# A change to a kernel

A Trainium2 kernel in raw Bass. Each change is traced through the code before it is run; then its result is given, and at the end why.

## The inputs

From the reference program:

~~~python
D_MODEL = 1024
BATCH = 1
SEQ = 1024
DEPTH = 1
DEC_BATCH = 8
DEC_SEQ = 4
PAST_LEN = 8192
PAGE_SIZE = 128
MIX_WIDTH = D_MODEL
POOL_WIDTH = MIX_WIDTH // 2
CONV_WIDTH = MIX_WIDTH - POOL_WIDTH
POOL_WINDOWS = (2, 4, 8, 16)
N_POOL_GROUPS = len(POOL_WINDOWS)
POOL_GROUP = POOL_WIDTH // N_POOL_GROUPS
POOL_STATE = max(POOL_WINDOWS) - 1
CONV_KERNEL = 31
CONV_STATE = CONV_KERNEL - 1
N_IN = POOL_WIDTH + 2 * CONV_WIDTH
PEER_HEADS = 8
PEER_KEY_DIM = 256
PEER_HALF = PEER_KEY_DIM // 2
N_KEYS = 128
N_EXPERTS = N_KEYS * N_KEYS
PEER_TOPK = 16
PEER_BLOCK = 128
N_MOD = 6
EPS = 1e-6
kernel_name = 'hybrid_pool_conformer_peer_adaln_step'
_drawn_inputs = setup_inputs
def setup_inputs(seed: int = 0) -> dict:
    key = jax.random.key(seed)
    ks = jax.random.split(key, 24)
    f32 = jnp.float32
    nrm = lambda k, shp, s: (jax.random.normal(k, shp, f32) * s).astype(f32)
    D = D_MODEL
    return {
        'x_prompt': nrm(ks[0], (BATCH, SEQ, D), 1.0),
        'x_sample': nrm(ks[1], (DEC_BATCH, DEC_SEQ, D), 1.0),
        'state_pool': nrm(ks[2], (DEPTH, DEC_BATCH, POOL_STATE, POOL_WIDTH), 1.0),
        'state_conv': nrm(ks[3], (DEPTH, DEC_BATCH, CONV_STATE, CONV_WIDTH), 0.5),
        'c_prompt': nrm(ks[4], (BATCH, D), 1.0),
        'c_sample': nrm(ks[5], (DEC_BATCH, D), 1.0),
        'w_ada': nrm(ks[6], (DEPTH, D, N_MOD * D), 0.5 * D ** -0.5),
        'b_ada': nrm(ks[7], (DEPTH, N_MOD * D), 0.02),
        'g_norm1': 1.0 + nrm(ks[8], (DEPTH, D), 0.05),
        'g_norm2': 1.0 + nrm(ks[9], (DEPTH, D), 0.05),
        'w_in': nrm(ks[10], (DEPTH, D, N_IN), D ** -0.5),
        'b_in': nrm(ks[11], (DEPTH, N_IN), 0.02),
        'w_pool': nrm(ks[12], (DEPTH, N_POOL_GROUPS, POOL_GROUP, POOL_GROUP), POOL_GROUP ** -0.5),
        'pool_scale': 1.0 + nrm(ks[13], (DEPTH, POOL_WIDTH), 0.1),
        'conv_w': nrm(ks[14], (DEPTH, CONV_KERNEL, 1, CONV_WIDTH), CONV_KERNEL ** -0.5),
        'conv_b': nrm(ks[15], (DEPTH, CONV_WIDTH), 0.02),
        'ln_g': 1.0 + nrm(ks[16], (DEPTH, CONV_WIDTH), 0.05),
        'ln_b': nrm(ks[17], (DEPTH, CONV_WIDTH), 0.02),
        'w_out': nrm(ks[18], (DEPTH, MIX_WIDTH, D), MIX_WIDTH ** -0.5),
        'b_out': nrm(ks[19], (DEPTH, D), 0.02),
        'w_query': nrm(ks[20], (DEPTH, D, PEER_HEADS * PEER_KEY_DIM), D ** -0.5),
        'sub_keys': nrm(ks[21], (DEPTH, PEER_HEADS, 2, N_KEYS, PEER_HALF), PEER_HALF ** -0.5),
        'u_table': nrm(ks[22], (DEPTH, N_EXPERTS, D), D ** -0.5),
        'v_table': nrm(ks[23], (DEPTH, N_EXPERTS, D), PEER_HEADS ** -0.5),
        'g_final': 1.0 + nrm(jax.random.fold_in(key, 99), (D,), 0.05),
    }
def setup_inputs(seed=0):
    import zlib
    import numpy as np
    out = dict(_drawn_inputs(seed))
    spreads = {}
    factors = {'g_norm2': 4.178,
     'b_in': 2.816,
     'pool_scale': 2.735,
     'conv_b': 8.0,
     'ln_g': 6.482,
     'ln_b': 21.447,
     'b_out': 6.887}
    for name, (base, spread) in spreads.items():
        noise = np.random.default_rng([zlib.crc32(name.encode()), seed]).standard_normal(out[name].shape)
        drawn = base * np.exp(spread * noise) if base else spread * noise
        out[name] = __import__('jax').numpy.asarray(drawn.astype(out[name].dtype))
    for name, factor in factors.items():
        out[name] = (out[name] * factor).astype(out[name].dtype)
    return out
~~~

## The kernel

This version passes the check below. Parts that the changes do not touch are left out, as marked.

~~~python
from contextlib import ExitStack
import concourse.bass as bass
from concourse import mybir
F32 = mybir.dt.float32
U32 = mybir.dt.uint32
ALU = mybir.AluOpType
ACT = mybir.ActivationFunctionType
AX = mybir.AxisListType.X
P = 128
D = 1024
KC = D // P
T = 1024
NB = T // P
NS = 8
TS = 4
S = NS * TS
# ... lines 17 to 26 left out
K = 16
NKEY = 128
HALF = 512
CH = 4
NCH = P // CH
NSG = S // 4
PARTS = 4
PK = H * K // PARTS
# ... lines 35 to 38 left out
LAST = NB - 1
SB = NB
GROUPS = [[0, 1], [2, 3, 4], [5, 6, 7, SB]]
NG = len(GROUPS)
GROUP_OF = {b: g for g, bs in enumerate(GROUPS) for b in bs}
PASSES = [[bs[i:i + 2] for i in range(0, len(bs), 2)] for bs in GROUPS]
ROOM = [None, 4.8, 4.4]
MAXP = 3 * P
MAXN = MAXP + S
W_IN, W_OUT, W_Q = (2, 1, 0), (0, 1), (0, 1, 2, 3)
HK = KC // 2
def group_tiles(g):
    out = [("in", g, m, h) for m in range(3) for h in range(2)]
    out += [("out", g, n, i, h) for n in range(len(PASSES[g])) for i in range(2) for h in range(2)]
    return out + [("q", g, q, h) for q in range(PARTS) for h in range(2)]
HEAD = [t for t in group_tiles(0) if t[0] == "in"]
TAIL = [t for t in group_tiles(0) if t[0] != "in"]
TILES = [("ada", n, h) for n in range(4) for h in range(2)] + HEAD + [("ada", n, h) for n in range(4, 10) for h in range(2)]
TILES += TAIL + [("ada", n, h) for n in (10, 11) for h in range(2)]
FIRST = len(TILES)
# ... lines 59 to 62 left out
TILE_NO = {t: i for i, t in enumerate(TILES)}
PLACE += [i % 2 for i in range(len(TILES) - FIRST)]
NTH = [sum(1 for j in range(i) if PLACE[j] == PLACE[i]) for i in range(len(TILES))]
BEFORE = [max([j for j in range(i) if PLACE[j] == PLACE[i]], default=None) for i in range(len(TILES))]
OUT_NO = {t: i for i, t in enumerate(t for t in TILES if t[0] == "out")}
# ... lines 68 to 78 stand in the diff
    out = []
    for part in range(PARTS):
        bs = GROUPS[g]
        out += [("q", part, b, 0) for b in bs] + [("q", part, bs[0], 1)]
        for a, b in zip(bs, bs[1:]):
# ... lines 84 to 94 stand in the diff
    return out + [("gap", 1), ("exp", *todo[-1]), ("turn", b), ("gap", 1), ("nrm", *todo[-1]), ("gap", 1), ("turned", b)]
def mixer_steps(g):
    bs = GROUPS[g]
    out = [("state",), ("gap", 1)] if SB in bs else []
    for i, b in enumerate(bs):
        out += [("xn", b)] + ([("gap", 2)] if i else []) + [("x", a) for a in bs[i - 1:i]]
    out += [("gap", 1), ("x", bs[-1])]
    out += [("gap", 2)] if SB in bs else []
# ... lines 103 to 106 left out
    for n, bl in enumerate(PASSES[g]):
        out += [("out", b, n, i, h) for i in range(2) for h in range(2) for b in bl]
        for b in bl:
            out += [("gap", 1 if b != SB else 3), ("add", b)]
        for b in bl:
            if b != SB:
                out += [("gap", 1), ("norm", b)]
        out += [("gap", 2)] + [("turn2", b) for b in bl if b != SB]
        if SB in bl:
            out += [("gap", 3), ("norm", SB), ("gap", 2), ("turn2", SB)]
    return out
COST = {"state": 3, "x": 1.5, "mean": 2.7, "var": 2.7, "out": 3.6, "turn2": 2, "q": 3.8, "s": 1.2, "state_out": 2}
COST_BLOCK = {"in": 0.88, "conv": 1.77, "pool": 0.45}
def lay_out():
    slots = [[] for _ in range((NB + 1) * NCH)]
    load = [0] * len(slots)
    scored = {}
    def cost(i):
        if i[0] in COST_BLOCK:
            return COST_BLOCK[i[0]] * sum(rows(b) for b in GROUPS[i[1]]) / P
        return COST.get(i[0], 0)
    def fill(items, at, room):
        last = at
        for i in items:
# ... lines 131 to 143 stand in the diff
        at, last = float(s0), s0
        for i in items:
# ... lines 146 to 153 stand in the diff
                at += max(s1 - at, 1) / n
                n -= 1
    at = 5
    for g in range(1, NG):
        steps = mixer_steps(g) + [("gap", 1)] + query_steps(g)
        if SB in GROUPS[g]:
            steps += [("state_out", s) for s in range(4)]
        at = fill(steps, at, ROOM[g])
    spread(top_steps([(part, 0) for part in range(1, PARTS)]), 0, 18)
    slots[5] += [("exp", 0, 0), ("nrm", 0, 0)]
    for b in range(1, NB):
        spread(top_steps([(part, b) for part in range(PARTS)]), 18 + 30 * (b - 1), 18 + 30 * b)
    spread(top_steps([(part, SB) for part in range(PARTS)]), 18 + 30 * LAST, NB * NCH - 3)
    return slots
def build(nc, x_prompt, x_sample, state_pool, state_conv, c_prompt, c_sample, w_ada, b_ada, g_norm1, g_norm2,
          w_in, b_in, w_pool, pool_scale, conv_w, conv_b, ln_g, ln_b, w_out, b_out, w_query, sub_keys,
# ... lines 170 to 176 stand in the diff
            return ctx.enter_context(nc.sbuf_tensor(name, shape, dt))
        def sem(name):
            return ctx.enter_context(nc.semaphore(name))
        ps = [ctx.enter_context(nc.psum_tensor(f"bank{i}", [P, HALF], F32)) for i in range(8)]
# ... lines 181 to 188 left out
        iota = sb("iota", [P, K])
# ... lines 190 to 194 left out
        keyt = sb("keyt", [P, 2 * H, NKEY])
# ... lines 196 to 208 left out
        h2t.append(hbuf[:, 3 * D:3 * D + KC * S].rearrange("p (k t) -> p k t", k=KC))
        st_out = hbuf[0:S, 0:4 * GW].rearrange("p (s n) -> p s n", s=4)
        new_rows = hbuf[:, 4 * GW:4 * GW + 2 * G * S].rearrange("p (a g t) -> p a g t", a=2, g=G)
        BX = PS - 1
# ... lines 213 to 227 left out
        h2 = sb("h2", [P, 2, D])
        y = sb("y", [P, D])
        scratch = sb("scratch", [P, D])
# ... lines 231 to 237 stand in the diff
        sv = sb("sv", [P, 4, K])
        si = sb("si", [P, 4, K], U32)
        sif = sb("sif", [P, 4, K])
        fpos = sb("fpos", [P, 2, K], U32)
        fhalf = sb("fhalf", [P, 2, 2 * K], U32)
        fhalff = sb("fhalff", [P, 2, 2 * K])
        keyno = sb("keyno", [P, 2, 2, K])
        fv = sb("fv", [P, 2, K])
        fsum = sb("fsum", [P, 2])
        gate = sb("gate", [P, RING, H, K])
        eidf = sb("eidf", [P, 3, H * K])
        eid = sb("eid", [P, RING, H * K], U32)
        eids = sb("eids", [P, PK], U32)
        eidt = sb("eidt", [P, RING, P], U32)
        dot = sb("dot", [P, 2, H * K])
        act_w = sb("act_w", [P, H * K])
# ... lines 254 to 263 left out
        more += [s_mem[:, :, :, :].rearrange("p s a m -> p s (a m)")]
# ... lines 265 to 267 left out
        s0 = v_ring[:, 4:6, :].rearrange("p a (b c k) -> p (a b) c k", b=2, k=P)
# ... lines 269 to 294 left out
        c_in, par_in, wp_in, key_in, bada_in, g2_in, gfin_in = (
            sem(n) for n in ("c_in", "par_in", "wp_in", "key_in", "bada_in", "g2_in", "gfin_in"))
        w_at = [sem(f"w_at{i}") for i in range(len(places))]
        xr_in = [sem(f"xr_in{i}") for i in range(2)]
        bout0_in, gt1_in, mod2_in = (sem(n) for n in ("bout0_in", "gt1_in", "mod2_in"))
        bout_in, gt1s_in, mod2s_in, gt2_in, h2_in, y_in = (
            sem(n) for n in ("bout_in", "gt1s_in", "mod2s_in", "gt2_in", "h2_in", "y_in"))
        u_in = [sem(f"u_in{i}") for i in range(NU)]
        v_in = [sem(f"v_in{i}") for i in range(NV)]
        mod_stored = [sem(f"mod_stored{i}") for i in range(2)]
# ... lines 305 to 312 stand in the diff
        mod_ps, mod_taken, modt_ps, modt_ready = (sem(n) for n in ("mod_ps", "mod_taken", "modt_ps", "modt_ready"))
        bada_zero, x_zero = sem("bada_zero"), sem("x_zero")
        xss, xstd, xn_ready, xt_ps, xt_taken, xs_ready = (
            sem(n) for n in ("xss", "xstd", "xn_ready", "xt_ps", "xt_taken", "xs_ready"))
        proj_ps, sig_ready, glu_done, hp_ready = (sem(n) for n in ("proj_ps", "sig_ready", "glu_done", "hp_ready"))
        diag_ready, diag_used, conv_taken, box_ready, pool_ps, pool_taken, head_ready = (
            sem(n) for n in ("diag_ready", "diag_used", "conv_taken", "box_ready", "pool_ps", "pool_taken", "head_ready"))
        mean_ps, xc_ready, sq_ready, var_ps, lnstd_ready, yn_ready, cm_ready = (
            sem(n) for n in ("mean_ps", "xc_ready", "sq_ready", "var_ps", "lnstd_ready", "yn_ready", "cm_ready"))
# ... lines 322 to 329 stand in the diff
        steps = lay_out()
        DVE_LAG = 1
# ... lines 332 to 338 stand in the diff
            i = GROUPS[GROUP_OF[b]].index(b)
            return i * P, rows(b)
        def h2_cols(b):
            return h2t[3] if b == SB else h2t[GROUPS[GROUP_OF[b]].index(b)]
# ... lines 343 to 350 left out
        def tile_used(i):
            t = TILES[i]
            if t[0] == "ada":
# ... lines 354 to 356 left out
            if t[0] == "out":
                b = PASSES[t[1]][t[2]][-1]
                return (mix_ps, b + 1) if t[3] and t[4] else (out_used, OUT_NO[t] // 4 * 3 + 2 * t[3] + t[4] + 1)
            return (q_ps, SCORE_NO[t[2], GROUPS[t[1]][-1]] + 1) if t[3] else (q_used, Q_NO[t] // 2 + 1)
        def projected_at(g, m, c):
            return 2 * G * (3 * g + m) + G + c + 1
        XUSE = []
        for bs in GROUPS:
# ... lines 365 to 371 stand in the diff
                if kind == "state":
                    transfers[s_] += [("xr", XNO["state", i] + 2) for i in range(2)]
                elif kind == "x":
                    transfers[s_].append(("xr", XNO["x", step[1]] + 2))
                elif kind == "in" and step[2:] == (2, 1, G - 1):
                    transfers[s_].append(("bout", step[1]))
                elif kind == "add":
                    transfers[s_ + 1].append(("x1", step[1]))
                    if step[1] == LAST:
                        transfers[s_ + 1].append(("gt1",))
                elif kind == "norm":
                    transfers[s_ + 2].append(("h2", step[1]))
                    if step[1] == LAST:
# ... lines 385 to 407 stand in the diff
                w, n = w_in, W_IN[t[2]]
            else:
                w, n = {"ada": w_ada, "out": w_out, "q": w_query}[t[0]], t[-2]
            h = t[-1] * HK * P
            return w[0, h:h + HK * P, n * HALF:(n + 1) * HALF].rearrange("(k p) n -> p k n", p=P)
        def tile_after(*t):
            i = TILE_NO[t]
            return next((j for j in range(i + 1, len(TILES)) if PLACE[j] == PLACE[i]), None)
        V_LAST, U_ALL = LAST * P + CH * (NSG + 2), NB * P + NSG * CH
# ... lines 417 to 423 left out
        def mod_row(eng, out, n, r, count, ready):
            src = mod_dram[2 * n:2 * n + 2].rearrange("n (j q) c -> q n j c", q=S)[r]
            eng.dma_start(out.rearrange("p (n j c) -> p n j c", n=2, j=4), src.unsqueeze(0).broadcast_to([count, 2, 4, P])).then_inc(ready, 16)
# ... lines 427 to 433 left out
        def _(sp):
# ... lines 435 to 438 left out
            def xr_load(i):
                use, b = XUSE[i]
                if i >= 2:
                    was, a = XUSE[i - 2]
                    if was == "state":
                        sp.wait_ge(zs_ps, 1)
                    elif was == "x":
# ... lines 446 to 474 left out
            def h2_load(p):
                sp.wait_ge(h2_stored[p % 2], 16 * (p // 2))
                sp.wait_ge(u_free, P * (p - 1))
# ... lines 478 to 493 stand in the diff
            def y_store(b):
                sp.wait_ge(y_ready, b + 1)
                sp.dma_start(y_prompt[0, b * P:(b + 1) * P, :], y[:, :]).then_inc(y_stored, 16)
# ... lines 497 to 518 left out
            def last_modulations():
# ... lines 520 to 522 left out
                sp.dma_start(gfin, g_final.rearrange("(a d) -> a d", a=1).broadcast_to([P, D])).then_inc(gfin_in, 16)
# ... lines 524 to 530 left out
            for j in range(4):
                sp.dma_start(bada[j * S:j * S + NR], b_ada[0].rearrange("(n j c) -> j n c", j=4, c=P)[j].unsqueeze(0).broadcast_to([NR, 12, P])
# ... lines 533 to 541 left out
            for i in range(4, FIRST + 2):
                if i == TILE_NO["ada", 4, 1]:
                    sp.wait_ge(par_ps, 1)
                tile(i)
                if i == TILE_NO["in", 0, 0, 0]:
                    sp.dma_start(wpn[:, :, :], w_pool[0].rearrange("g c d -> c g d")).then_inc(wp_in, 16)
                elif i == TILE_NO["in", 0, 1, 0]:
                    for j in range(4):
                        sp.dma_start(g2q[j * S:j * S + NR], g_norm2[0].rearrange("(i j c) -> j i c", i=2, j=4)[j].unsqueeze(0).broadcast_to([NR, 2, P])
# ... lines 551 to 553 left out
                elif i == TILE_NO["out", 0, 0, 0, 1]:
                    xr_load(2)
                    xr_load(3)
                elif i == TILE_NO["q", 0, 2, 1]:
                    x1_store(0)
# ... lines 559 to 574 stand in the diff
                for t in todo:
                    if t[0] == "xr":
                        xr_load(t[1])
                    elif t[0] == "bout":
                        bout_load(t[1])
                    elif t[0] == "x1":
# ... lines 581 to 590 stand in the diff
                        sample_gt1()
                    elif t[0] == "mod2":
                        sample_mod2()
                    elif t[0] == "mod":
                        last_modulations()
                p = s // NCH
                if s % NCH == NCH - 2 and 0 < p < NB:
                    h2_load(p + 1)
                if s % NCH == 3 and p >= 2:
                    y_store(p - 2)
                    y_load(p - 1)
            y_store(LAST)
            sp.wait_ge(x1_stored[SB % 2], 16 * (SB // 2 + 1))
# ... lines 604 to 613 left out
        def _(pool):
# ... lines 615 to 629 left out
            for g, w in enumerate(WIN):
# ... lines 631 to 665 left out
            def u_fetch(b, k):
                n = b * P + k
                if k % PK == 0:
                    if b < NB:
                        pool.wait_ge(found, TOP_NO[k // PK, b] + 1)
# ... lines 671 to 709 left out
        def _(act):
# ... lines 711 to 755 left out
            def pooled(g, c):
                act.wait_ge(pool_ps, g * G + c + 1)
                np = prompt_cols(g)
                last = act.activation(mixt[:, c, 0:np], ps[4 + c % 2][:, 0:np], ACT.Copy, scale=psc[:, c:c + 1])
                if all_cols(g) > np:
                    last = act.activation(mixt[:, c, np:np + S], ps[7][:, P + c * S:P + (c + 1) * S], ACT.Copy, scale=psc[:, c:c + 1])
# ... lines 762 to 778 left out
            def h2_columns(b):
                act.wait_ge(h2_ps, b + 1)
                for h in range(2 if b < NB else 0):
                    last = act.activation(h2_cols(b)[:, 4 * h:4 * h + 4, :], ps[pair(b)[h]][:, :].rearrange("p (a t) -> p a t", a=4), ACT.Copy)
                if b == SB:
                    last = act.activation(h2_cols(b), ps[pair(b)[0]][:, 0:KC * S].rearrange("p (k t) -> p k t", k=KC), ACT.Copy)
                last.then_inc(h2t_ready, 1)
            def query(part, b):
                i, n = SCORE_NO[part, b], rows(b)
                act.wait_ge(q_ps, i + 1)
                if i >= 2:
                    act.wait_ge(s_ps, i - 1)
# ... lines 791 to 803 stand in the diff
                act.activation(g, g, ACT.Exp).then_inc(exp_ready, 1)
            def state_rows(s):
                act.wait_ge(st_ps, s + 1)
                n = (PS, CS, S, S)[s]
                act.activation(st_out[0:n, s], ps[2 + s % 2][0:n, :], ACT.Copy).then_inc(st_ready, 1)
# ... lines 809 to 812 left out
            def take_weights(b):
# ... lines 814 to 816 left out
                act.activation(actt[:, :], ps[6][:, P:2 * P], ACT.Copy).then_inc(act_taken, 1)
            def spread(b, i):
                act.wait_ge(act_taken, b + 1)
                if b == 0 and i == 0:
                    act.wait_ge(x_zero, 1)
                n = b * P + S * i
                if n >= 2 * S:
                    act.wait_ge(v_free, n - S)
                if b < NB:
                    src = actt[:, :].rearrange("p (j r) -> p j r", j=4)[:, :, 8 * i:8 * i + 8]
                else:
                    src = actt[:, 0:S].rearrange("p (r j) -> p j r", j=TS)
                spots = act_x[:, i % 2, :, XB:XB + 8 * S].rearrange("p j (r c) -> p j r c", c=S)[:, :, :, 0]
                act.activation(spots, src, ACT.Copy).then_inc(x_ready, 1)
# ... lines 831 to 838 left out
            def keys(i):
                act.wait_ge(key_ps, i + 1)
                act.activation(keyt[:, 4 * i:4 * i + 4, :], ps[7 - i % 2][:, :].rearrange("p (a m) -> p a m", a=4), ACT.Copy).then_inc(key_ready, 1)
# ... lines 842 to 851 left out
            for m in (0, 2):
# ... lines 853 to 857 left out
                if m == 0:
# ... lines 859 to 862 left out
                    for c, w in enumerate(WIN):
                        act.activation(wpw[:, c, :], wpn[:, c, :], ACT.Copy, scale=1.0 / w)
                    act.drain()
                    act.activation(wpn[:, :, :], wpn[:, :, :], ACT.Copy, scale=-1.0).then_inc(wp_ready, 1)
            for c in range(PE_CONV):
                while made < len(ahead) and batch_freed(0, *ahead[made]) <= batch_no(0, c, NQ - 1) + 1:
# ... lines 869 to 881 stand in the diff
            h2_columns(0)
            for part, b in SCORES[:2 * PARTS]:
                if (part, b) == (0, 1):
# ... lines 885 to 887 left out
                take_scores(part, b)
            for p in range(NB + 1):
                for c in range(NCH):
                    if p and c == 0:
                        take_weights(p - 1)
                    if p and c in SPREAD_AT:
                        spread(p - 1, SPREAD_AT.index(c))
# ... lines 895 to 900 left out
                    for step in steps[p * NCH + c]:
# ... lines 902 to 934 left out
                        elif kind == "q":
                            part, b, h = step[1:]
                            if b == GROUPS[GROUP_OF[b]][-1]:
# ... lines 938 to 945 stand in the diff
                            state_rows(step[1])
            take_weights(NB)
            spread(NB, 0)
            fin_root(LAST)
            fin_root(NB)
        @block.vector
        def _(dve):
            def modulation(n):
                dve.wait_ge(mod_ps, 2 * n + 2)
                if n >= 2:
                    if n - 2 < 4:
                        dve.wait_ge(modt_ps, n - 1)
                    else:
                        dve.wait_ge(mod_stored[n % 2], 16 * ((n - 6) // 2 + 1))
                m = modst[:, n % 2]
                last = dve.tensor_tensor(m, ps[n % 2][:, 0:P], bada[:, n], ALU.add)
                if n in (8, 9):
                    dve.drain()
                    last = dve.scalar_tensor_tensor(out=m, in0=m, scalar=1.0, in1=g2q[:, n - 8], op0=ALU.add, op1=ALU.mult)
                last.then_inc(mod_taken, 1)
            def norm_x(b):
# ... lines 967 to 969 left out
                dve.tensor_tensor_reduce(scratch[0:n, :], x, x, 1.0, 0.0, ALU.mult, ALU.add, s[:, 0:1]).then_inc(xss, 1)
# ... lines 971 to 981 left out
            def sample_columns():
                t0, n = cols(SB)
                dve.wait_ge(xt_taken, SB + 1)
# ... lines 985 to 988 left out
                dve.tensor_tensor(hs, hs, modt[:, 0, :, 1:NR].unsqueeze(3).broadcast_to(shape), ALU.add).then_inc(xs_ready, 1)
# ... lines 990 to 997 left out
            def glu(g, c):
# ... lines 999 to 1001 left out
                last = dve.scalar_tensor_tensor(out=zc[:, c, CS:CS + np], in0=bank[:, 0:np], scalar=bi[:, 4 + c:5 + c],
                                                in1=mixt[:, G + c, 0:np], op0=ALU.add, op1=ALU.mult)
                if SB in GROUPS[g]:
                    last = dve.scalar_tensor_tensor(out=zcs[:, c, :, CS:CS + TS], in0=bank[:, np:np + S].rearrange("p (b t) -> p b t", b=NS),
                                                    scalar=bi[:, 4 + c:5 + c],
                                                    in1=mixt[:, G + c, np:np + S].rearrange("p (b t) -> p b t", b=NS),
                                                    op0=ALU.add, op1=ALU.mult)
                last.then_inc(glu_done, 1)
            def boxes(g):
                dve.wait_ge(hp_ready, g * G + G)
                todo = [(box_a, box_b, zp, BX + prompt_cols(g))]
                if SB in GROUPS[g]:
                    todo.append((box_as, box_bs, zps, BX + TS))
                for a, b, z, n in todo:
                    dve.tensor_tensor(a[..., 0:n], z[..., 1:n + 1], z[..., 0:n], ALU.add)
                    dve.drain()
                    dve.tensor_tensor(b[..., 2:n], a[:, 1:4, ..., 2:n], a[:, 1:4, ..., 0:n - 2], ALU.add)
                    dve.drain()
                    dve.tensor_tensor(a[:, 2:4, ..., 6:n], b[:, 1:3, ..., 6:n], b[:, 1:3, ..., 2:n - 4], ALU.add)
                    dve.drain()
                    last = dve.tensor_tensor(b[:, 2:3, ..., 14:n], a[:, 3:4, ..., 14:n], a[:, 3:4, ..., 6:n - 8], ALU.add)
                last.then_inc(box_ready, 1)
            def taps(c0, c1):
                np = prompt_cols(0)
                for j in range(CK):
                    for c in range(c0, c1):
                        m, z, w = mixt[:, G + c, 0:np], zc[:, c, j:j + np], cw[:, j, c:c + 1]
                        if j == 0:
                            dve.tensor_scalar(m, z, w, cb[:, c:c + 1], ALU.mult, ALU.add)
                        else:
# ... lines 1032 to 1039 stand in the diff
            def centre(g):
                n = all_cols(g)
                dve.wait_ge(mean_ps, g + 1)
                m = mixt[:, G:2 * G, 0:n]
                dve.tensor_tensor(m, m, ps[4][:, 0:n].unsqueeze(1).broadcast_to([P, G, n]), ALU.subtract).then_inc(xc_ready, 1)
            def scale(g):
# ... lines 1046 to 1050 left out
                dve.tensor_tensor(m, m, rs[:, 0:n].unsqueeze(1).broadcast_to([P, G, n]), ALU.mult).then_inc(yn_ready, 1)
            def add_x(b):
# ... lines 1053 to 1063 left out
                dve.tensor_tensor(x, x, scratch[0:n, :], ALU.add).then_inc(x1_ready, 1)
                dve.drain()
                dve.tensor_tensor_reduce(scratch[0:n, :], x, x, 1.0, 0.0, ALU.mult, ALU.add, nst[0:n, b % 2, 0:1]).then_inc(ss_done, 1)
                dve.drain()
            def norm(b):
# ... lines 1069 to 1082 left out
                dve.tensor_tensor(h, h, mod2[0:n, S2], ALU.add).then_inc(h2_ready, 1)
                dve.drain()
            def top16(vals, idx, src, rep):
                dve.max(vals[:, 0:8], src)
                dve.drain()
                dve.match_replace(rep, vals[:, 0:8], src, -3.0e38)
                dve.max_index(idx[:, 0:8], vals[:, 0:8], src)
                dve.drain()
                dve.max(vals[:, 8:16], rep)
                dve.drain()
# ... lines 1093 to 1102 stand in the diff
                shape = [P, 2, K, K]
                dve.tensor_tensor(hot[:, :, :, :], fhalff[:, :, a * K:(a + 1) * K].unsqueeze(3).broadcast_to(shape),
                                  iota[:, :].unsqueeze(1).unsqueeze(1).broadcast_to(shape), ALU.is_equal)
                dve.drain()
                dve.tensor_tensor(hot[:, :, :, :], hot[:, :, :, :], sif[:, a:4:2, :].unsqueeze(2).broadcast_to(shape), ALU.mult)
                dve.drain()
                dve.tensor_reduce(keyno[:, a], hot[:, :, :, :], AX, ALU.add)
                dve.drain()
# ... lines 1111 to 1132 stand in the diff
                    dve.tensor_copy(fhalff[:, :, :], fhalf[:, :, :])
                elif i == 4:
                    dve.tensor_tensor(g, fv[:, :, :], fv[:, :, 0:1].broadcast_to([P, 2, K]), ALU.subtract)
                    dve.drain().then_inc(top_ready, 1)
                    key_numbers(0)
                else:
                    key_numbers(1)
                    e = eidf[:, b % 3, where]
                    dve.scalar_tensor_tensor(out=e.rearrange("p (a k) -> p a k", a=2),
                                             in0=keyno[:, 0], scalar=float(NKEY), in1=keyno[:, 1], op0=ALU.mult, op1=ALU.add)
                    dve.drain()
                    dve.tensor_copy(eid[:, b % RING, where], e)
                    dve.drain().then_inc(found, 1)
            def normalise(part, b):
                g = gate[:, b % RING, 2 * part:2 * part + 2, :]
                dve.wait_ge(exp_ready, TOP_NO[part, b] + 1)
                dve.tensor_reduce(fsum[:, 0:2], g, AX, ALU.add)
# ... lines 1150 to 1152 left out
                dve.tensor_tensor(g, g, fsum[:, 0:2].unsqueeze(2).broadcast_to([P, 2, K]), ALU.mult)
# ... lines 1154 to 1158 left out
            def new_states():
                dve.wait_ge(q_ps, len(SCORES))
                for a, (z, n) in enumerate(((zps, PS), (zcs, CS))):
# ... lines 1162 to 1164 left out
            def chunk(b, c):
# ... lines 1166 to 1168 left out
                for j in range(CH):
# ... lines 1170 to 1172 left out
                    dve.tensor_tensor_reduce(u_ring[:, n % NU], u_ring[:, n % NU], h2[:, b % 2], 1.0, 0.0, ALU.mult, ALU.add,
                                             dot[:, b % 2, k:k + 1]).then_inc(u_free, 1)
                dve.drain()
            def weigh(b):
                if b < NB:
                    dve.wait_ge(gel_ready, PARTS * (b + 1))
                    dve.tensor_tensor(act_w[:, :], dot[:, b % 2], gate[:, b % RING].rearrange("p h k -> p (h k)"), ALU.mult)
                else:
                    dve.wait_ge(gel_ready, PARTS * NB + 1)
# ... lines 1182 to 1189 left out
            def finish(b):
# ... lines 1191 to 1199 left out
                dve.tensor_tensor_reduce(scratch[:, :], y[:, :], y[:, :], 1.0, 0.0, ALU.mult, ALU.add, st[:, 2:3]).then_inc(fin_ss, 1)
# ... lines 1201 to 1221 left out
            dve.scalar_tensor_tensor(out=modt[:, 1], in0=m[:, KC:2 * KC, 0:NR], scalar=1.0, in1=g1t.unsqueeze(2).broadcast_to([P, KC, NR]),
                                     op0=ALU.add, op1=ALU.mult).then_inc(modt_ready, 1)
# ... lines 1224 to 1228 left out
            for n in (8, 9):
                modulation(n)
# ... lines 1231 to 1238 left out
            for p in range(NB + 1):
                for c in range(NCH):
                    if p < NB or c < NSG:
                        chunk(p, c)
                    slot = p * NCH + c - DVE_LAG
                    for step in steps[slot] if slot >= 0 else []:
# ... lines 1245 to 1252 left out
                        elif kind == "x" and step[1] == SB:
# ... lines 1254 to 1260 left out
                        elif kind == "var":
                            scale(step[1])
                        elif kind == "add":
# ... lines 1264 to 1269 stand in the diff
                            normalise(*step[1:])
                        elif kind == "turned":
                            transposed_numbers(step[1])
                        elif kind == "state_out" and step[1] == 0:
                            new_states()
                    if p == 0 and c in (8, 9):
                        modulation(2 + c)
# ... lines 1277 to 1282 left out
                    if p == LAST and c == NCH - 1:
                        for q in range(4):
                            dve.tensor_copy(eids[q * S:(q + 1) * S, :], eid[q * S:(q + 1) * S, SB % RING, q * PK:(q + 1) * PK])
                        dve.drain().then_inc(fold_ready, 1)
            finish(LAST)
            finish(NB)
        @block.tensor
        def _(pe):
            def tile(*t):
                i = TILE_NO[t]
                pe.wait_ge(w_at[PLACE[i]], 16 * (NTH[i] + 1))
                return places[PLACE[i]]
            def modulation(n):
                if n >= 2:
                    pe.wait_ge(mod_taken, n - 1)
                bank = ps[n % 2]
                for h in range(2):
                    w = tile("ada", n, h)
                    for k in range(HK):
                        for j in range(4):
                            last = pe.matmul(bank[j * S:(j + 1) * S, 0:P], ct[:, h * HK + k, :], w[:, k, j * P:(j + 1) * P],
                                             start=(h + k == 0), stop=(h * HK + k == KC - 1))
                    last.then_inc(mod_ps, 1)
# ... lines 1306 to 1308 left out
            def keys_turned(i):
                pe.wait_ge(key_in, 16)
                if i >= 2:
                    pe.wait_ge(key_ready, i - 1)
                for a in range(4):
                    last = pe.transpose(ps[7 - i % 2][:, a * P:(a + 1) * P], krow[:, 4 * i + a, :], ident[:, :])
                last.then_inc(key_ps, 1)
# ... lines 1316 to 1392 left out
            def mix(b, p, i, h):
# ... lines 1394 to 1412 left out
                elif b == PASSES[g][p][-1]:
                    last.then_inc(out_used, 1)
# ... lines 1415 to 1422 left out
            def query(part, b, h):
# ... lines 1424 to 1427 left out
                elif h == 0 and part:
                    pe.wait_ge(qt_ready, SCORE_NO[part - 1, b] + 1)
# ... lines 1430 to 1433 left out
                if h:
                    last.then_inc(q_ps, 1)
                elif b == GROUPS[g][-1]:
                    last.then_inc(q_used, 1)
            def scores(part, b):
                i = SCORE_NO[part, b]
                pe.wait_ge(qt_ready, i + 1)
                if i:
                    pe.wait_ge(s_taken, i)
# ... lines 1443 to 1451 left out
                last.then_inc(s_ps, 1)
            def numbers(b, p):
                pe.wait_ge(found, TOP_NO[PARTS - 1, b] + 1)
# ... lines 1455 to 1481 left out
            def weights(b):
                pe.wait_ge(act_ready, b + 1)
                pe.wait_ge(eidt_ready, turned[min(b, LAST)])
# ... lines 1485 to 1490 left out
            def tokens(b, c):
# ... lines 1492 to 1496 left out
                n_rows = NCH if b < NB else NSG
# ... lines 1498 to 1516 left out
            modulation(0)
# ... lines 1518 to 1520 left out
            modulation(1)
            modulation(2)
# ... lines 1523 to 1527 left out
            modulation(3)
            modulation_turned(2)
            modulation_turned(3)
            for m in range(3):
# ... lines 1532 to 1550 stand in the diff
                    mix(b, 0, i, h)
            for part, b in SCORES[:2 * PARTS]:
                if part == 0:
# ... lines 1554 to 1556 left out
                scores(part, b)
# ... lines 1558 to 1560 left out
            modulation(10)
            modulation(11)
            for p in range(NB + 1):
                for c in range(NCH):
# ... lines 1565 to 1568 left out
                    for step in steps[p * NCH + c]:
# ... lines 1570 to 1603 left out
def kernel(**inputs):
# ... lines 1605 to 1610 left out
    for name in _INS:
        a = _np.ascontiguousarray(inputs[name])
        arrays[f"in_{name}_dram"] = a
        args.append(nc.dram_tensor(f"in_{name}_dram", a.shape, _mybir.dt.from_np(a.dtype), kind="ExternalInput").ap())
    for i, shape in enumerate(_OUTS):
        args.append(nc.dram_tensor(f"out_{i}_dram", shape, _mybir.dt.float32, kind="ExternalOutput").ap())
# ... lines 1617 to 1619 left out
~~~

## The check

Each version is built for the chip and then run in the instruction-level simulator with its race detector on. The run must end, and the outputs must be finite and agree with the reference within bounds. A version can fail by a data race, a semaphore race, a deadlock, NaN or inf, wrong values, a read of memory that it has not written, or a refusal by the build. The simulator fills memory that was never written with NaN and refuses most reads of bytes that still belong to an earlier tile.

## Change 1, to the kernel above

~~~diff
--- before.py
+++ after.py
@@ -68,11 +68,9 @@
 Q_NO = {t: i for i, t in enumerate(t for t in TILES if t[0] == "q")}
 def rows(b):
     return P if b < NB else S
-SCORES = [(0, 0), (1, 0), (0, 1), (1, 1), (2, 0), (2, 1), (3, 0), (3, 1)]
+SCORES = [(0, 0), (1, 0), (2, 0), (0, 1), (1, 1), (2, 1), (3, 0), (3, 1)]
 SCORES += [(part, b) for bs in GROUPS[1:] for part in range(PARTS) for b in bs]
 SCORE_NO = {x: i for i, x in enumerate(SCORES)}
-SPILLS = [x for x in SCORES if x[1]]
-SPILL_NO = {x: i for i, x in enumerate(SPILLS)}
 TOPS = [(part, b) for b in range(NB + 1) for part in range(PARTS)]
 TOP_NO = {x: i for i, x in enumerate(TOPS)}
 def query_steps(g):
@@ -84,11 +82,14 @@
             out += [("q", part, b, 1), ("s", part, a)]
         out.append(("s", part, bs[-1]))
     return out
+def first_piece(b):
+    return 0 if b < 2 else 2
 def top_steps(todo):
     out = []
     for i, x in enumerate(todo):
         was = todo[i - 1:i]
-        out += [("top", *x, 0)] + [("exp", *w) for w in was] + [("top", *x, 1), ("top", *x, 2)] + [("nrm", *w) for w in was]
+        out += [("top", *x, j) for j in range(first_piece(x[1]), 1)] + [("exp", *w) for w in was]
+        out += [("top", *x, j) for j in range(max(1, first_piece(x[1])), 3)] + [("nrm", *w) for w in was]
         last = [w[1] for w in was if w[0] == PARTS - 1]
         out += [("turn", b) for b in last] + [("top", *x, i) for i in range(3, PIECES)] + [("turned", b) for b in last]
     b = todo[-1][1]
@@ -131,13 +132,15 @@
             if i[0] == "gap":
                 at = max(at, last + i[1])
                 continue
+            if i[0] == "s":
+                at = max(at, scored.get("last", 0) + 2)
             while load[at] >= (room if at >= NCH else 8):
                 at += 1
             slots[at].append(i)
             load[at] += cost(i)
             last = at
             if i[0] == "s":
-                scored[i[1:]] = at
+                scored[i[1:]] = scored["last"] = at
         return at
     def spread(items, s0, s1):
         n = sum(1 for i in items if i[0] == "top")
@@ -146,8 +149,8 @@
             if i[0] == "gap":
                 at = max(at, last + i[1])
                 continue
-            if i[0] == "top" and i[3] == 0 and i[1:3] in scored:
-                at = max(at, scored[i[1:3]] + 4)
+            if i[0] == "top" and i[3] == first_piece(i[2]) and i[1:3] in scored:
+                at = max(at, scored[i[1:3]] + 1)
             last = int(at)
             slots[last].append(i)
             if i[0] == "top":
@@ -170,7 +173,6 @@
           u_table, v_table, g_final, y_prompt, y_sample, pool_prompt, conv_prompt, pool_sample, conv_sample):
     x1_dram = nc.dram_tensor("x1_scratch", [NT, D], F32, kind="Internal").ap()
     h2_dram = nc.dram_tensor("h2_scratch", [NB + 1, P, D], F32, kind="Internal").ap()
-    s_dram = nc.dram_tensor("score_scratch", [NB + 1, PARTS, P, 4 * NKEY], F32, kind="Internal").ap()
     mod_dram = nc.dram_tensor("mod_scratch", [12, P, P], F32, kind="Internal").ap()
     with ExitStack() as ctx:
         def sb(name, shape, dt=F32):
@@ -231,7 +233,7 @@
         st = sb("st", [P, 6])
         qt = sb("qt", [P, 2, 4, P])
         s_mem = sb("s_mem", [P, 4, 4, NKEY])
-        s_sb, s_out = s_mem[:, 0:2], s_mem[:, 2:4]
+        tops = sb("tops", [P, PARTS, 2, 4 * K])
         work = sb("work", [P, 2 * K * K])
         comb, comb_rep, s_rep = work[:, 0:K * K], work[:, K * K:2 * K * K], work[:, K * K:K * K + NKEY]
         hot = work[:, :].rearrange("p (a b c) -> p a b c", a=2, b=K)
@@ -305,8 +307,6 @@
         mod_last = sem("mod_last")
         x1_stored = [sem(f"x1_stored{i}") for i in range(2)]
         h2_stored = [sem(f"h2_stored{i}") for i in range(2)]
-        s_stored = [sem(f"s_stored{i}") for i in range(2)]
-        s_in = [sem(f"s_in{i}") for i in range(2)]
         st_stored, y_stored = sem("st_stored"), sem("y_stored")
         const_ready, csil_ready, ct_ps, ct_ready, par_ps, par_ready, key_ps, key_ready, wp_ready = (
             sem(n) for n in ("const_ready", "csil_ready", "ct_ps", "ct_ready", "par_ps", "par_ready", "key_ps", "key_ready", "wp_ready"))
@@ -322,8 +322,8 @@
         zs_ps, zs_ready, new_ready, st_ps, st_ready = (sem(n) for n in ("zs_ps", "zs_ready", "new_ready", "st_ps", "st_ready"))
         mix_ps, x1_ready, ss_done, std_done, h2_ready, h2_ps, h2t_ready = (
             sem(n) for n in ("mix_ps", "x1_ready", "ss_done", "std_done", "h2_ready", "h2_ps", "h2t_ready"))
-        out_used, q_used, q_ps, qt_ready, s_ps, s_taken, s_used, top_ready, exp_ready, found = (
-            sem(n) for n in ("out_used", "q_used", "q_ps", "qt_ready", "s_ps", "s_taken", "s_used", "top_ready", "exp_ready", "found"))
+        out_used, q_used, q_ps, qt_ready, s_ps, s_taken, top_ready, exp_ready, found = (
+            sem(n) for n in ("out_used", "q_used", "q_ps", "qt_ready", "s_ps", "s_taken", "top_ready", "exp_ready", "found"))
         eidt_ps, eidt_ready, fold_ready = sem("eidt_ps"), sem("eidt_ready"), sem("fold_ready")
         u_free, v_free, gel_ready, act_ready, act_ps, act_taken, x_ready, acc_free, fin_ss, fin_std, y_ready = (
             sem(n) for n in ("u_free", "v_free", "gel_ready", "act_ready", "act_ps", "act_taken", "x_ready", "acc_free", "fin_ss", "fin_std", "y_ready"))
@@ -332,7 +332,14 @@
         SPREAD_AT = (0, 1, 10, 18)
         turned = [sum(1 for s_ in range((p + 1) * NCH) for step in steps[s_] if step[0] == "turn") for p in range(NB + 1)]
         def s_at(part, b):
-            return s_sb[:, TOP_NO[part, b] % 2] if b else s0[:, part]
+            return ps[7].rearrange("p (a m) -> p a m", a=4) if b > 1 else s_mem[:, part] if b else s0[:, part]
+        TOP_MEM = {2: 4, 3: 0, 4: 1, 5: 2, 6: 3, 7: 4, SB: 0}
+        def best(part, b):
+            if b < 2:
+                return sv[:, :, :], si[:, :, :]
+            q = TOP_MEM[b]
+            m = tops[:, part] if q == 4 else s_mem[:, q].rearrange("p a m -> p (a m)").rearrange("p (r v k) -> p r v k", r=PARTS, v=2)[:, part]
+            return m[:, 0].rearrange("p (a k) -> p a k", a=4), m[:, 1].bitcast(U32).rearrange("p (a k) -> p a k", a=4)
         def norm_tile(b):
             return h2[:, b] if b < 2 else xr_at("x1", b)[0:rows(b)]
         def cols(b):
@@ -365,7 +372,6 @@
             XUSE += ([("state", 0), ("state", 1)] if SB in bs else []) + [("x", b) for b in bs] + [("x1", b) for b in bs]
         XNO = {use: i for i, use in enumerate(XUSE)}
         transfers = [[] for _ in range((NB + 1) * NCH)]
-        spilled, loaded_at = {(part, 1): 0 for part in range(PARTS)}, {}
         for s_, todo in enumerate(steps):
             for step in todo:
                 kind = step[0]
@@ -385,23 +391,9 @@
                         transfers[s_ + 2].append(("mod2",))
                 elif kind == "turn2" and step[1] < LAST:
                     transfers[s_ + 1].append(("xr", XNO["x1", step[1]] + 2))
-                elif kind == "s":
-                    transfers[s_ + 1].append(("spill", *step[1:]))
-                    spilled[step[1:]] = s_ + 1
                 elif kind == "state_out":
                     transfers[s_ + 1].append(("state", step[1]))
         transfers[12].append(("mod",))
-        for s_, todo in enumerate(steps):
-            for step in todo:
-                if step[0] == "top":
-                    part, b, i = step[1:]
-                    n = TOP_NO[part, b] + 2
-                    if i == 3 and n < len(TOPS) and n >= PARTS + 2:
-                        at = max(s_ + 1, spilled[TOPS[n]] + 1)
-                        transfers[at].append(("scores", *TOPS[n]))
-                        loaded_at[TOPS[n]] = at
-                    elif i == 0 and n >= PARTS + 4:
-                        assert loaded_at[part, b] < s_, (part, b)
         def tile_source(i):
             t = TILES[i]
             if t[0] == "in":
@@ -478,16 +470,6 @@
                 for q in range(P // rows(p)):
                     n = rows(p)
                     sp.dma_start(h2[q * n:(q + 1) * n, p % 2], h2_dram[p, 0:n]).then_inc(h2_in, 16)
-            def spill(part, b):
-                n = SPILL_NO[part, b]
-                sp.wait_ge(s_taken, SCORE_NO[part, b] + 1)
-                sp.dma_start(s_dram[b, part], s_out[:, n % 2].rearrange("p a m -> p (a m)")).then_inc(s_stored[n % 2], 16)
-            def scores_load(part, b):
-                i, n = TOP_NO[part, b], SPILL_NO[part, b]
-                sp.wait_ge(s_stored[n % 2], 16 * (n // 2 + 1))
-                if i >= PARTS + 2:
-                    sp.wait_ge(s_used, i - 1)
-                sp.dma_start(s_sb[:, i % 2].rearrange("p a m -> p (a m)"), s_dram[b, part]).then_inc(s_in[i % 2], 16)
             def y_load(b):
                 sp.wait_ge(x1_stored[b % 2], 16 * (b // 2 + 1))
                 sp.dma_start(y[:, :], x1_dram[b * P:(b + 1) * P, :]).then_inc(y_in, 16)
@@ -559,16 +541,6 @@
                     x1_store(1)
                     xr_load(4)
                     xr_load(5)
-                elif i == TILE_NO["q", 0, 3, 1]:
-                    spill(0, 1)
-                elif i == TILE_NO["ada", 10, 0]:
-                    spill(1, 1)
-                elif i == TILE_NO["ada", 11, 0]:
-                    spill(2, 1)
-                elif i == FIRST:
-                    spill(3, 1)
-            for part in range(2):
-                scores_load(part, 1)
             sp.dma_start(pool_sample[0, :, 0:PS - TS, :], state_pool[0, :, TS:PS, :]).then_inc(st_stored, 16)
             sp.dma_start(conv_sample[0, :, 0:CS - TS, :], state_conv[0, :, TS:CS, :]).then_inc(st_stored, 16)
             for s, todo in enumerate(transfers):
@@ -581,10 +553,6 @@
                         x1_store(t[1])
                     elif t[0] == "h2":
                         h2_store(t[1])
-                    elif t[0] == "spill":
-                        spill(*t[1:])
-                    elif t[0] == "scores":
-                        scores_load(*t[1:])
                     elif t[0] == "state":
                         state_store(t[1])
                     elif t[0] == "gt1":
@@ -791,13 +759,7 @@
                 act.activation(qt[:, i % 2, :, 0:n], q_bank(b)[:, 0:4 * n].rearrange("p (a t) -> p a t", a=4), ACT.Copy).then_inc(qt_ready, 1)
             def take_scores(part, b):
                 act.wait_ge(s_ps, SCORE_NO[part, b] + 1)
-                to = s0[:, part]
-                if b:
-                    n = SPILL_NO[part, b]
-                    if n >= 2:
-                        act.wait_ge(s_stored[n % 2], 16 * (n // 2))
-                    to = s_out[:, n % 2]
-                act.activation(to, ps[7][:, :].rearrange("p (a m) -> p a m", a=4), ACT.Copy).then_inc(s_taken, 1)
+                act.activation(s_at(part, b), ps[7][:, :].rearrange("p (a m) -> p a m", a=4), ACT.Copy).then_inc(s_taken, 1)
             def softmax(part, b):
                 act.wait_ge(top_ready, TOP_NO[part, b] + 1)
                 g = gate[:, b % RING, 2 * part:2 * part + 2, :]
@@ -869,13 +831,11 @@
                     diagonals(0, *ahead[made])
                     made += 1
                 convolved(0, c)
+            for i in range(4):
+                keys(i)
             for c in range(G):
                 pooled(0, c)
-            keys(0)
-            keys(1)
             squares(0)
-            keys(2)
-            keys(3)
             ln_root(0)
             swish(0)
             h2_root(0)
@@ -938,8 +898,6 @@
                                 next_tile("q", GROUP_OF[b], part, h)
                             if h:
                                 query(part, b)
-                        elif kind == "s":
-                            take_scores(*step[1:])
                         elif kind == "exp":
                             softmax(*step[1:])
                         elif kind == "state_out":
@@ -1032,8 +990,8 @@
                             last = dve.scalar_tensor_tensor(out=m, in0=z, scalar=w, in1=m, op0=ALU.mult, op1=ALU.add)
                     if j < CK - 1:
                         dve.drain()
-                    if j in (16, 26):
-                        n = 4 + (j - 16) // 5
+                    if j in (14, 27):
+                        n = 4 + j // 27 * 2
                         modulation(n)
                         modulation(n + 1)
                 last.then_inc(conv_taken, c1 - c0)
@@ -1093,10 +1051,17 @@
                 dve.max_index(idx[:, 8:16], vals[:, 8:16], rep)
                 dve.drain()
             def key_top(part, b, i):
-                top16(sv[:, i], si[:, i], s_at(part, b)[:, i], s_rep)
-            def pair_top(j):
-                dve.tensor_tensor(comb.rearrange("p (a b) -> p a b", a=K), sv[:, 2 * j].unsqueeze(2).broadcast_to([P, K, K]),
-                                  sv[:, 2 * j + 1].unsqueeze(1).broadcast_to([P, K, K]), ALU.add)
+                vals, idx = best(part, b)
+                top16(vals[:, i], idx[:, i], s_at(part, b)[:, i], s_rep)
+            def key_tops(part, b):
+                dve.wait_ge(s_ps, SCORE_NO[part, b] + 1)
+                for i in range(4):
+                    key_top(part, b, i)
+                dve.drain().then_inc(s_taken, 1)
+            def pair_top(part, b, j):
+                vals = best(part, b)[0]
+                dve.tensor_tensor(comb.rearrange("p (a b) -> p a b", a=K), vals[:, 2 * j].unsqueeze(2).broadcast_to([P, K, K]),
+                                  vals[:, 2 * j + 1].unsqueeze(1).broadcast_to([P, K, K]), ALU.add)
                 dve.drain()
                 top16(fv[:, j], fpos[:, j], comb, comb_rep)
             def key_numbers(a):
@@ -1111,22 +1076,19 @@
             def piece(part, b, i):
                 g = gate[:, b % RING, 2 * part:2 * part + 2, :]
                 where = slice(part * PK, (part + 1) * PK)
-                n = TOP_NO[part, b]
                 if i == 0:
-                    if b:
-                        dve.wait_ge(s_in[n % 2], 16 * ((n - PARTS) // 2 + 1))
-                    else:
-                        dve.wait_ge(s_taken, SCORE_NO[part, 0] + 1)
+                    dve.wait_ge(s_taken, SCORE_NO[part, b] + 1)
                     key_top(part, b, 0)
                 elif i == 1:
                     key_top(part, b, 1)
                     key_top(part, b, 2)
                 elif i == 2:
-                    key_top(part, b, 3)
-                    dve.tensor_copy(sif[:, :, :], si[:, :, :]).then_inc(s_used, 1)
-                    pair_top(0)
+                    if b < 2:
+                        key_top(part, b, 3)
+                    dve.tensor_copy(sif[:, :, :], best(part, b)[1])
+                    pair_top(part, b, 0)
                 elif i == 3:
-                    pair_top(1)
+                    pair_top(part, b, 1)
                     dve.tensor_scalar(fhalf[:, :, 0:K], fpos[:, :, :], 4, None, ALU.logical_shift_right)
                     dve.tensor_scalar(fhalf[:, :, K:2 * K], fpos[:, :, :], K - 1, None, ALU.bitwise_and)
                     dve.drain()
@@ -1264,6 +1226,8 @@
                             add_x(step[1])
                         elif kind == "norm":
                             norm(step[1])
+                        elif kind == "s":
+                            key_tops(*step[1:])
                         elif kind == "top":
                             piece(*step[1:])
                         elif kind == "nrm":
@@ -1532,19 +1496,19 @@
                 for h in range(2):
                     for c in range(G):
                         project(0, m, h, c)
+            modulation(4)
+            modulation(5)
             for c in range(PE_CONV):
                 convolve(0, c, 0, NQ)
-            modulation(4)
-            modulation(5)
             keys_turned(0)
             keys_turned(1)
             for n in range(6, 10):
                 modulation(n)
+            keys_turned(2)
+            keys_turned(3)
             for c in range(G):
                 pool_out(0, c)
             mean(0)
-            keys_turned(2)
-            keys_turned(3)
             variance(0)
             for b, i in ((0, 0), (0, 1), (1, 0)):
                 for h in range(2):
~~~

### Trace

1. The hunks, in order:
   - `SCORES` moves (2,0) ahead of (0,1), and the `SPILLS` tables go.
   - `top_steps` starts at piece 2 for b >= 2.
   - `fill` spaces "s" steps by 2 slots. `spread` needs `scored + 1`.
   - `s_dram`, `s_stored`, `s_in` and `s_used` go. `tops` [P,4,2,64] arrives.
   - `s_at` names bank 7, `s_mem[:, part]` or `s0`. `best` maps results by `TOP_MEM`.
   - The SP spills and loads go.
   - `take_scores` serves only blocks 0 and 1. `key_tops` on Vector serves the others and increments `s_taken`.
   - The keys, modulations 4 and 5 and the `taps` indices move.

2. Shapes of the new storage. `tops` takes 4*2*64*4 = 2048 bytes per partition. `s_mem[:, q]` holds 4*128 = 512 words and `best` splits it as 4*2*64 = 512. `m[:, 0]` is [P,64] and becomes [P,4,16]. `m[:, 1].bitcast(U32)` keeps 4-byte elements at an aligned start. `ps[7].rearrange(...)` gives [P,4,128] from 512 words. The operands fit; the SBUF total cannot be formed from the printed lines.

3. Are the new Vector reads of PSUM legal? `top16` takes `src` in bank 7 for `max`, `match_replace` and `max_index`, while `vals` and `rep` are in SBUF. Each has at most one PSUM tensor input, and the outputs are in SBUF. The Trainium skill's PSUM page allows Vector one PSUM input. Legal.

4. Who orders bank 7 for b >= 2? PE writes it under `pe.wait_ge(s_taken, i)` and ends with `s_ps`. `key_tops` waits `s_ps >= SCORE_NO + 1`, runs four `key_top` calls, then does `dve.drain().then_inc(s_taken, 1)`. For (0,2), `SCORE_NO` is 8: PE waits `s_taken >= 8` (all from ACT), Vector waits `s_ps >= 9`, and `s_taken` becomes 9. A middle one, (0,5), has number 20 and raises it to 21. The last, (3,SB), has number 35 and raises it to 36. No ACT read of the scores remains for b >= 2, since the "s" branch is gone there.

5. Can two engines meet one `s_taken` wait? ACT makes increments 1 to 8, Vector 9 to 36. Vector cannot make the ninth before PE has seen 8, because `s_ps` 9 follows that wait. `piece` waits on at most 8, for b < 2 only. The chain orders them.

6. Does group 2's sample pool output in `ps[7][:, P + c * S:...]` overwrite scores still being read? That output needs `box_ready`, made by Vector after the group's `glu` calls, and these follow group 1's last `key_tops` in Vector program order with a drain. Its own wait is in lines left out. The printed dependency chain gives the order.

7. Lifetimes in `s_mem`. Block 1 reads `s_mem[:, part]` in slots 18 to 48, part 0 by about 26, part 1 by about 33. Block 3 writes slot 0 and block 4 slot 1 during group 1's queries. Group 1 starts at slot 5 with roughly 63 for "in", 85 for conv, 5 for pool, 43 for "out" and the rest near 15, at 8 a slot before slot 32 and 4.8 from there, plus gaps: the queries begin in the forties. Blocks 5 and 6 reuse slots 2 and 3 in group 2, far past 48. All these accesses are on Vector, with drains between.

8. Reuse by later blocks. `tops` serves block 2 (from slot 48 to about 78) and block 7, whose scores come late in group 2. SB reuses slot 0 after block 3's pieces end near 108. Group 2 needs over 60 slots after group 1, so SB's first score falls well past 108. No live result is overwritten.

9. Does `piece` read results before `key_tops` writes them? `spread` places piece 2 at `scored + 1` or later, and both run with the same `DVE_LAG`, so program order puts `key_tops` first and its drain closes it. For b >= 2 pieces 0 and 1 never appear: `range(2, 1)` is empty and `range(2, 3)` gives piece 2. `sif` is copied there, and `pair_top` drains before any use.

10. Could `key_tops` spoil `work` between pieces? `comb` is filled and consumed inside one `pair_top`, `hot` inside one `key_numbers`, `s_rep` inside one `top16`, each drained. `fv`, `fpos`, `fhalff`, `sif` and `keyno` cross pieces, and none is touched by `key_tops`.

11. The ACT writes for block 1. `s_mem` is also a weight place. The old code wrote `s_mem[:, 2]` at score (0,1), before (2,0); the new write to `s_mem[:, 0]` comes after (2,0). The last tile there, `("q", 0, 0, 1)`, is last read by PE's `query(0, 1, 1)`, ahead of the `s_ps` increment that this write waits for. `s0[:, 2]` is now written before (0,1), but that storage is `v_ring[:, 4:6]`, one weight tile wide, and `s0[:, 0]` already hits it at (0,0).

12. Does the new `SCORES` order deadlock the tile loads? Parts 0, 1 and 2 must now be resident together, six half tiles, since (0,1) releases part 0 after (2,0). If a part 2 tile shared a place with a part 0 tile, SP would wait on a release behind it. `places` and `PLACE` before `FIRST` are in lines left out, though `more` adds several places. This stays open, with nothing printed showing such sharing. The `q_ps` thresholds follow the new numbers.

13. The moved start-up work. PE `modulation(4)` and `(5)` wait `mod_taken >= 3` and `4`, met by modulations 2 and 3 before `taps`. In `taps`, j = 14 gives n = 4 and j = 27 gives 4 + 1*2 = 6. `keys_turned(2)` waits `key_ready >= 1`; ACT now runs `keys(0)` to `keys(3)` before `pooled`, matching PE, which turns all four before `pool_out`. PE modulations 8 and 9 need Vector's 6 and 7 inside `taps`, which need no `key_ready`. No cycle appears.

14. Exponent order. `("exp", w)` now follows piece 5 directly for b >= 2, while `top_ready` comes from piece 4, an earlier step, and `nrm` follows piece 2. ACT waits for Vector work that does not depend on it. Closed.

15. Weighing. The riskiest new access is Vector reading bank 7 directly, closed by the `s_taken` increment on the drain in `key_tops`. The open risks are the place assignment in step 12 and the unseen space total. No printed line leads to a failure, so the forecast is a pass.

Verdict before the run: it passes the check (chance of passing: 73 in 100).

### Result

The version failed with a data race.

~~~text
RaceCondition: Single-core race (core 0)
READ(gate) without proper synchronization with prior op WRITE(gate) which is DVE instruction #3046, but this READ is only synchronized with DVE instructions through #3015.
Prior Instruction I-14802 : DVE TensorTensor out=[dt.float32@gate_set+352:[[384, 128], [1, 32]]] in=[dt.float32@fv_set:[[32, 128], [1, 32]], dt.float32@fv_set:[[32, 128], [16, 2], [0, 16]]] op=AluOpType.subtract 
Current Instruction I-10016 : ACT Activation wait:S[top_ready]>=24 out=[dt.float32@gate_set+352:[[384, 128], [1, 32]]] in=[dt.float32@gate_set+352:[[384, 128], [1, 32]], 0, 1, 0] func=ActivationFunctionType.Exp  update:S[exp_ready]++1
~~~

## Trying a fix

The message has the ACT `Exp` of `softmax(3, 5)`: offset 352 is `gate` ring entry 2, part 3, and the wait of 24 is `TOP_NO[3, 5] + 1`. Its data is written by DVE #3046, yet the wait vouches only for #3015. So another piece 4 made increment 24 first. `TOP_NO` assumes blocks in order, but `spread` starts block 6 at slot 168 (18 + 30 * 5) even if block 5 is still unfinished. The new `scored["last"] = at` with `+ 2` gives the 28 scores of groups 1 and 2 at least two slots each, which likely pushes (3,5) past 168, so (0,6) reaches `top_ready` earlier. `found` and `exp_ready` count alike. A repair must keep all pieces in `TOPS` order; starting each spread no earlier than the previous one's last piece does so and keeps the score spacing.

~~~diff
--- before.py
+++ after.py
@@ -145,5 +145,5 @@
     def spread(items, s0, s1):
         n = sum(1 for i in items if i[0] == "top")
-        at, last = float(s0), s0
+        at, last = float(max(s0, scored.get("top", 0))), s0
         for i in items:
             if i[0] == "gap":
@@ -155,4 +155,5 @@
             slots[last].append(i)
             if i[0] == "top":
+                scored["top"] = last
                 at += max(s1 - at, 1) / n
                 n -= 1
~~~

Block 6 can now begin only in the slot of block 5's last piece and is appended behind it, so increment 24 of `top_ready` belongs to (3,5), and `found` and `exp_ready` follow the same order. Blocks whose predecessor finishes inside its window do not move, and no storage is added. Remaining risks are late numbers for the Pool's prefetch in block 5, whose part 3 is used from slot 184, and a fault in the later blocks hidden so far. A pass is more likely. Chance of passing: 77 in 100.

The patched version passed the check.

The pass confirms that keeping the pieces in `TOPS` order clears the race, and that the new start-up order and storage hold in the simulator; the patched version was not run on a chip. The patch cures the fault and keeps the two-slot score gap. It gives up the fixed start of a block whose predecessor overruns. Only the last piece is chained: `exp`, `turn` and `nrm` tails may still overlap the next block, as before. So the patch itself orders `top_ready` and `found`, which pieces increment, but not `exp_ready`, which the unchained `exp` steps increment; for that one the statement above rests on where this layout puts those steps.

## Why change 1 failed

A wait for less than the total of a semaphore's equal increments names a particular producer only if the increments come in the assumed order. The rule comes from the code and the message: `softmax` reads `top_ready` as a position in `TOPS`, and only `lay_out` keeps that order. `scored` does not hold block 6 back, since `query_steps` scores (0,6), (1,6) and (2,6) before (3,5). Before the change the layout had no forced gap between scores. That this gap is what made block 5 overrun is inferred, since the slot of (3,5) depends on lines of `mixer_steps` that are left out. A chip would be harmed: ACT may exponentiate stale `gate` words, and interleaved pieces overwrite shared `sif`, `fv` and `fpos`.

The trace in hindsight. Step 14 went wrong. It said the `exp` wait was safe because "`top_ready` comes from piece 4, an earlier step", taking `top_ready >= TOP_NO + 1` to mean this tile's increment. Step 10 is true as far as it goes but too narrow: it asked only whether `key_tops` disturbs `fv`, `fpos` and `sif`, and missed another block's pieces. Step 15's "No printed line leads to a failure" is false, because the printed `spread` and its fixed starts do. Step 9 checked where a piece may start, never where a block ends, and steps 7 and 8 took nominal window ends (48, 78, 108) as real ones.

The printed loop `spread(..., 18 + 30 * (b - 1), 18 + 30 * b)` carries nothing from block to block, while `at = max(at, scored[...] + 1)` can overrun `s1`. The earlier kernel had the same fixed starts and passed; its layout evidently kept the blocks in order. The patched version carries the slot of the last piece over to the next call.

To carry over. When a change delays items in a static schedule whose blocks start at fixed slots, check that the delayed block's counted pieces, and those that share scratch, still come before the next block's. A wait of the form `count >= index + 1` that stands for one particular item, and scratch that carries values from one piece to the next, rely on that order.
